# A change to a kernel

A Trainium2 kernel in raw Bass. Each change is traced through the code before it is run; then its result is given, and at the end why.

## The inputs

From the reference program:

~~~python
D_MODEL = 1024
BATCH = 1
SEQ = 512
DEPTH = 1
N_META = 16
HEAD_DIM = 64
SWA_Q_HEADS = D_MODEL // (2 * HEAD_DIM)
SWA_KV_HEADS = max(SWA_Q_HEADS // 4, 1)
SWA_GROUP = SWA_Q_HEADS // SWA_KV_HEADS
FOX_HEADS = D_MODEL // (2 * HEAD_DIM)
SWA_Q_W = SWA_Q_HEADS * HEAD_DIM
SWA_KV_W = SWA_KV_HEADS * HEAD_DIM
FOX_W = FOX_HEADS * HEAD_DIM
D_MIX = SWA_Q_W + FOX_W
OFF_QA = SWA_Q_W
OFF_KA = OFF_QA + SWA_KV_W
OFF_VA = OFF_KA + SWA_KV_W
OFF_QB = OFF_VA + FOX_W
OFF_KB = OFF_QB + FOX_W
OFF_VB = OFF_KB + FOX_W
D_PROJ = OFF_VB + FOX_HEADS
WINDOW = 128
BLOCK = 128
N_BUCKETS = 32
MAX_DISTANCE = 128
D_FF = -(-8 * D_MODEL // (3 * 256)) * 256
EPS = 1e-6
NEG_INF = -1e30
DEPTH_2 = 2
CONF_WIDTH = 512
CONF_KERNEL = 31
SC_WIDTH = 512
SC_KERNEL = 3
MLA_HEADS = 8
QK_NOPE = 64
QK_ROPE = 32
V_HEAD = 64
Q_LORA = 384
KV_LORA = 256
MLA_WIDTH = MLA_HEADS * V_HEAD
ROPE_THETA = 10000.0
Q_BLOCK = 128
N_BRANCH = 3
LN_EPS = 1e-5
RMS_EPS = 1e-6
ADA_SCALE = 0.5
def setup_inputs(seed=0):
    out = dict(first_inputs(seed))
    for name, value in second_inputs(seed + 1).items():
        if name != "x":
            out[name + "_2"] = value
    return out
def setup_inputs(seed=0):
    import zlib
    import numpy as np
    out = dict(_drawn_inputs(seed))
    spreads = {}
    factors = {'sinks': 8.0,
     'b_ada_2': 4.742,
     'conv_a_w_2': 3.335,
     'conv_a_b_2': 8.0,
     'ln_a_g_2': 8.0,
     'ln_a_b_2': 8.0,
     'w_a_out_2': 3.112,
     'q_norm_g_2': 8.0,
     'kv_norm_g_2': 8.0,
     'w_uq_2': 8.0,
     'w_ukv_2': 5.327,
     'w_c_out_2': 5.282}
    for name, (base, spread) in spreads.items():
        noise = np.random.default_rng([zlib.crc32(name.encode()), seed]).standard_normal(out[name].shape)
        drawn = base * np.exp(spread * noise) if base else spread * noise
        out[name] = __import__('jax').numpy.asarray(drawn.astype(out[name].dtype))
    for name, factor in factors.items():
        out[name] = (out[name] * factor).astype(out[name].dtype)
    return out
~~~

## The kernel

This version passes the check below. Parts that the changes do not touch are left out, as marked.

~~~python
import math
from contextlib import ExitStack
import numpy as np
import concourse.bass as bass
from concourse import mybir
ALU = mybir.AluOpType
ACT = mybir.ActivationFunctionType
AX = mybir.AxisListType
F32 = mybir.dt.float32
F32R = mybir.dt.float32r
I32 = mybir.dt.int32
P = 128
T = 512
NM = 16
D = 1024
KD = D // P
DH = 64
HEADS = 8
# ... lines 19 to 72 left out
        self.eng.wait_ge(self.sem, self.base + mark)
    def link(self, ins):
        self.need(self.mark(ins))
TF1, TF2 = 3 + NB + 1 + 3 + 6 + 6 + KF + KD - 1, 66
FILL1 = (5 + 3 + 4 + 4 + KF + 1, 4 + 3 + 4 + 4 + KF + 1)
FILL2 = 55
EARLY = KD // 2
SQ1, SQ2 = 4 * KD, 5 + 2 * KC + EARLY + KD
SPREADS1 = 4
SQUARES2 = 5 + KC + KD
NORM1, NORM2 = 4, 6
SP1, SP2 = 2 * KD, KD + 5 + 3 * KC + KD
OWN1, OWN2 = 134, 196
BATCHES = 2 * HEADS * 2
FOX_BATCHES = BATCHES // 2
# ... lines 88 to 96 stand in the diff
        t = i // KD
        return t, i % KD, KD, S_Q2 + t // 2, t % 2
    t = (i - n1) // 4
    return Q2_TILES + QA_TILES + t, (i - n1) % 4, 4, S_OF + t // 4, t % 4
def tiles_ended(j):
    return [dense_step(i)[0] for i in range(dense_until(j - 1), dense_until(j))
            if dense_step(i)[1] == dense_step(i)[2] - 1]
SPLITS = {j0 + k: (g, k) for j0, g in ((2, 8), (9, 9), (15, 10), (22, 11), (27, 12)) for k in range(4)}
def batch_head(j):
    return 2 * (j // 4) + j % 2
def batch_blocks(j):
    first = j // 2 % 2 == 0
    if j < FOX_BATCHES:
        return (0, 3) if first else (1, 2)
    return (0, 1) if first else (2, 3)
def batch_keys(j, b):
    return NM + P * (b + 1 if j < FOX_BATCHES else min(b, 1) + 1)
def batch_columns(j):
    first, second = batch_blocks(j)
    n1, n2 = batch_keys(j, first), batch_keys(j, second)
    c2 = T - NM if j < FOX_BATCHES and second == 3 else T
    return ((first, n1, 0, 0), (second, n2, c2, n1))
def batch_turned(j):
    first, second = batch_blocks(j)
    if j >= FOX_BATCHES:
# ... lines 122 to 125 left out
def program(nc, a, out):
    ctx = ExitStack()
    with ctx:
        base = (nc.sbuf_base + 31) // 32 * 32
        at = [base]
        def sb_at(name, shape, dt, offset):
            assert offset + 4 * int(np.prod(shape[1:])) <= nc.sbuf_usable_end // 32 * 32, name
            return nc.alloc_sbuf_tensor_at(name, shape, dt, offset=offset)
        def sb(name, shape, dt=F32, offset=None):
            if offset is not None:
                at[0] = offset
            t = sb_at(name, shape, dt, at[0])
            at[0] += (4 * int(np.prod(shape[1:])) + 31) // 32 * 32
            return t
# ... lines 140 to 144 left out
        Xh = sb_at("Xh", [P, KD, T], F32R, o_xh)
        o_xl = at[0]
        Xl1 = sb("Xl1", [P, KD, NM + T], F32R)
        Xf1 = sb_at("Xf1", [P, KD, NM + T], F32, o_xl)
        Xl = sb_at("Xl", [P, KD, T], F32R, o_xl)
        Xf = sb_at("Xf", [P, KD, T], F32, o_xl)
        o_wlo = at[0]
        w_raw = sb("w_raw", [P, NBUF, SLOT])
        w_lo = sb_at("w_lo", [P, NBUF, SLOT], F32R, o_wlo)
# ... lines 154 to 163 left out
        pos = sb_at("pos", [P, T], I32, at[0])
# ... lines 165 to 190 left out
        Qa = sb("Qa", [P, 4, T])
        o_kb = at[0]
        Kb = sb("Kb", [P, HEADS, NM + T])
        o_ka = at[0]
        at[0] += 4 * (NM + T)
        V = sb("V", [P, NB, 640])
        Vm = sb("Vm", [P, 640])
        y1 = sb_at("y1", [P, KD, T], F32, o_qb)
        o_fox = [in_phase(o_kb + 8 * (NM + T) * i) for i in range(4)]
        assert all(o + 8 * T <= o_kb + 8 * (NM + T) * (i + 1) for i, o in enumerate(o_fox))
        fox_h = [sb_at(f"fox_h{i}", [P, T], F32R, o_fox[i]) for i in range(4)]
        fox_l = [sb_at(f"fox_l{i}", [P, T], F32R, o_fox[i] + 4 * T) for i in range(4)]
# ... lines 203 to 210 left out
        PTm = sb("PTm", [P, 2, 2 * P], offset=o_p + 15040)
        o_end = at[0]
        brow = sb_at("brow", [P, HEADS, ROW], F32, o_qb)
        assert 4 * HEADS * ROW <= 4 * (HEADS + 4) * T
        tabb_hi = sb("tabb_hi", [33, HEADS, P], F32R, offset=o_p)
        o_hot = at[0]
        onehot = sb("onehot", [33, ROW])
        onehot_r = sb_at("onehot_r", [33, ROW], F32R, o_hot)
        tabb_lo = sb("tabb_lo", [33, HEADS, P], F32R)
        assert at[0] <= o_end
        cum_tri = sb("cum_tri", [P, NM + T], offset=o_end)
        metaT = sb("metaT", [P, KD, NM])
        sqm = sb("sqm", [P, KD, NM])
        accm = sb("accm", [P, NM])
        Rm = sb("Rm", [P, NM])
        wf = sb("wf", [P, KD, 8])
        wf_hi = sb("wf_hi", [P, KD, 8], F32R)
        wf_lo = sb("wf_lo", [P, KD, 8], F32R)
# ... lines 229 to 235 stand in the diff
        y = sb("y", [P, KD, T])
        act_h = sb("act_h", [P, 4, T], F32R)
        act_l = sb("act_l", [P, 4, T], F32R)
        ada_w = sb("ada_w", [P, 2, D])
        cact = sb("cact", [P, D])
        sgate = sb_at("sgate", [P, 2, T], F32, R0 + KF * 4 * T + 4 * D)
        ada_prod = sb("ada_prod", [P, D], offset=R0 + KF * 4 * T)
        Q = sb("Q", [P, HEADS, T], offset=R0)
        K = sb("K", [P, HEADS, T])
        Vc = sb("Vc", [P, NB, T])
        o_pc = at[0]
        Pc = sb("Pc", [P, tri(NB) * P])
        PTc = [sb("PTc0", [P, tri(NB) * P]), sb_at("PTc1", [P, tri(NB) * P], F32, o_sq + 4 * T)]
        o_yc = at[0]
# ... lines 250 to 282 left out
        def bank(b, n=T, p0=0, p1=P, c0=0):
            return ps[p0:p1, b * T + c0:b * T + c0 + n]
# ... lines 285 to 301 left out
        bank_read = [sem("bank_read0"), sem("bank_read1")]
# ... lines 303 to 337 left out
        pads_zero = sem("pads_zero")
# ... lines 339 to 345 left out
        s_full = sem("s_full")
# ... lines 347 to 350 left out
        pt_done = sem("pt_done")
# ... lines 352 to 388 left out
        def _(sp):
            for i in range(4):
                sp.dma_start(h[:, 2 * i:2 * i + 2, :], a["xT"][:, 2 * i:2 * i + 2, :]).then_inc(x_in[i], 16)
            def load(g):
                sp.dma_start(w_raw[:, g % NBUF, :], a["w"][g, :, :]).then_inc(w_landed[g % NBUF], 16)
            for g in range(N_SLOTS):
                if g >= NBUF:
                    sp.wait_ge(slot_done, g - NBUF + 1)
                load(g)
            for i in range(4):
                sp.wait_ge(ln_out, 2 * i + 2)
                sp.dma_start(out[:, 2 * i:2 * i + 2, :], h[:, 2 * i:2 * i + 2, :]).then_inc(out_done, 16)
            sp.wait_ge(out_done, 64)
        @block.gpsimd
# ... lines 403 to 409 stand in the diff
            pool.wait_ge(x_in[3], 16)
            for dst, src in ((mask, "mask"), (vec2, "vec2"), (ropec, "ropec"), (cum_tri, "cum_tri")):
                view = dst[:, :, :] if len(dst.shape) == 3 else dst[:, :]
                pool.dma_start(view, a[src]).then_inc(consts_in, 16)
            pool.dma_start(bfb[:, :], a["b_forget"].partition_broadcast(P)).then_inc(consts_in, 16)
            pool.dma_start(sinkb[:, :], a["sinks"].partition_broadcast(P)).then_inc(consts_in, 16)
            pool.dma_start(pos[:, :], a["positions"].partition_broadcast(P)).then_inc(pos_in, 16)
            def add_up(n, norm, tiles):
                if not (isinstance(norm, int) and norm == 0):
                    pool.wait_ge(consts_in, 16 * N_CONST)
                    pool.wait_ge(sum_full, norm)
                (first, s0, c0), (second, s1, c1) = tiles[:2]
                pool.wait_ge(s0, c0)
                pool.wait_ge(s1, c1)
                nc.gpsimd.tensor_tensor(acc[:, :], first, second, ALU.add).then_inc(sq_added, 2)
                for j, (src, ready, count) in enumerate(tiles[2:]):
# ... lines 426 to 430 left out
            for i in range(2):
                heads = slice(HEADS // 2 * i, HEADS // 2 * (i + 1))
# ... lines 433 to 436 left out
            nc.gpsimd.memset(Qb[DH:P, :, :], 0.0).then_inc(rows_zero, 1)
            def skew(dst, c0, n):
                src = scratch[:, c0:c0 + P * (ROW - 1)].rearrange("h (p r) -> p h r", r=ROW - 1)[:, :, 0:n]
# ... lines 440 to 446 left out
            pool.dma_start(Kb[64:65, :, :], cum[:, :]).then_inc(aug_in, 16)
# ... lines 448 to 457 left out
            for L in range(LAYERS):
# ... lines 459 to 466 left out
                nc.gpsimd.tensor_copy(K[DH:P, :, :], krope[DH:P, 0:1, :].to_broadcast([DH, HEADS, T])
# ... lines 468 to 478 left out
        def _(pe):
# ... lines 480 to 488 left out
            def keep_busy(n, o_, cols=P):
                for _ in range(n):
# ... lines 491 to 493 left out
            def w(g, c0, n=P):
                return w_hi[:, g % NBUF, c0:c0 + n], w_lo[:, g % NBUF, c0:c0 + n]
# ... lines 496 to 513 left out
            def token_sums(norm, n_added, late, b):
# ... lines 515 to 517 left out
                for t in range(NB):
                    last = nc.tensor.matmul(bank(b, 1, c0=t), acc[:, t * P:(t + 1) * P], ones[:, 0:1], start=t == 0,
                                            stop=not late and t == NB - 1)
                for i in late:
                    pe.wait_ge(sq_ready, KD * norm + i + 1)
                    for t in range(NB):
                        last = nc.tensor.matmul(bank(b, 1, c0=t), sq[:, i % 2, t * P:(t + 1) * P], ones[:, 0:1],
                                                start=False, stop=i == KD - 1 and t == NB - 1)
                last.then_inc(sum_full, 1)
            def spread(n, b):
                pe.wait_ge(diag_done, n)
                for t in range(NB):
                    last = nc.tensor.matmul(bank(b, P, c0=P * t), ones[:, :], tmp[:, 1, t * P:(t + 1) * P],
                                            start=True, stop=True)
                last.then_inc(r_spread, 1)
            def bias_row(hd):
# ... lines 534 to 538 left out
                for o_, c in ((bank(4, ROW_W), slice(0, ROW_W)), (bank(5, ROW_M), slice(ROW_W, ROW))):
# ... lines 540 to 542 left out
            HALF = (NM + T) // 2
            def joined(k, half):
                c = slice(HALF * half, HALF * (half + 1))
                return Xh1[:, k, c], Xl1[:, k, c]
            def keys_tile(g, j, first_row):
                wait_fill(fills, j)
                for k in range(KD):
# ... lines 550 to 552 left out
                    for half in range(2):
                        last = mm3(bank(2 * j + half, HALF), whi, wlo, *joined(k, half), k == 0, k == KD - 1)
# ... lines 555 to 557 left out
            def warm_up(n, b):
                for _ in range(n):
# ... lines 560 to 571 left out
            for k in range(KD):
                pe.wait_ge(lo_done, k + 1)
                split_ready(0, k // 2)
                for j in range(2):
                    whi, wlo = w(0, k * 2 * P + j * P)
                    for half in range(2):
                        last = mm3(bank(2 * j + half, HALF), whi, wlo, *joined(k, half), k == 0, k == KD - 1)
# ... lines 579 to 582 left out
            for half in range(2):
                for k in range(KD):
                    last = mm3(bank(B_O + half, HALF, 0, 8), wf_hi[:, k, :], wf_lo[:, k, :], *joined(k, half),
# ... lines 586 to 588 left out
            for t in range(NB):
                nc.tensor.transpose(bank(4, P, c0=P * t), va[:, NM + t * P:NM + (t + 1) * P], ident[:, :])
# ... lines 591 to 594 left out
            for t in range(NB):
                nc.tensor.transpose(bank(B_O, 8, c0=32 + 8 * t), cum[:, NM + t * P:NM + (t + 1) * P],
                                    ident[0:8, 0:8])
            nc.tensor.transpose(bank(B_O, 8, 0, NM, c0=32 + 8 * NB), cum[:, 0:NM], ident[0:8, 0:8]
# ... lines 599 to 603 left out
            for g in (3, 4):
                split_ready(g)
                for t in range(NB):
                    if g == 3 and t % 2 == 0:
                        pe.wait_ge(bank_read[t // 2], fills.f[t // 2].val())
                    for kk in range(4):
                        k = 4 * (g - 3) + kk
                        whi, wlo = w(g, kk * T, T)
                        c = slice(NM + t * P, NM + (t + 1) * P)
# ... lines 613 to 624 left out
                if g == 3:
# ... lines 626 to 629 left out
                    for t in range(NB):
                        last = nc.tensor.matmul(bank(B_ST, T - P * t, 0, 8, c0=P * t), ls[:, t, :],
                                                cum_tri[:, 0:T - P * t], start=False, stop=t == NB - 1)
                    last.then_inc(cum_full, 1)
            split_ready(5)
            for j in range(2):
                pe.wait_ge(v_read, 2 + j)
                pair_tile(5, j, fills, None, Xh1[:, :, NM:NM + T], Xl1[:, :, NM:NM + T], 1 - j
                          ).then_inc(tile_full if j == 0 else slot_done, 1)
            def buffer(j, c0, n, p1=P):
                return ps[0:p1, 2 * T * (1 + j % 2) + c0:2 * T * (1 + j % 2) + c0 + n]
            def fox_scores(j):
                hd = batch_head(j)
                for b, n, c0, _ in batch_columns(j):
                    q = Qb[:, hd, b * P:(b + 1) * P]
                    if b == 3:
                        nc.tensor.matmul(buffer(j, c0, NM), q, Kb[:, hd, 0:NM], start=True, stop=True)
                        last = nc.tensor.matmul(buffer(j, T, T), q, Kb[:, hd, NM:NM + T], start=True, stop=True)
# ... lines 648 to 676 stand in the diff
                for i, (_, _, _, r0) in enumerate(units):
                    nc.tensor.transpose(buffer(j, P * i, P, NM), Pr[:, j % 2, r0:r0 + NM], ident[:, :])
                r0_of = {b: r0 for b, _, _, r0 in units}
                for m_, (b, k) in enumerate(batch_turned(j)):
                    kk = k if j < FOX_BATCHES else k - max(b - 1, 0)
                    c = r0_of[b] + NM + P * kk
                    last = nc.tensor.transpose(buffer(j, 2 * P + P * m_, P), Pr[:, j % 2, c:c + P], ident[:, :])
                last.then_inc(t_full, 1)
            def values(j):
                if j % 4 == 1 and j >= 8:
                    pe.wait_ge(o_lo, j // 4 - 1)
                pe.wait_ge(pt_done, j + 1)
                first, second = batch_blocks(j)
                turned = batch_turned(j)
                def pair(x):
                    return x.rearrange("p (b q) -> p b q", b=2)
                heads = []
                for e in range(2):
                    hd = batch_head(j - 1 + e)
                    cols = slice(P + DH * hd, P + DH * (hd + 1)) if hd < HEADS else slice(DH * e, DH * (e + 1))
                    head = bank(B_O + j // 4 % 2, T, DH * e, DH * (e + 1)).rearrange("p (b q) -> p b q", b=NB)
                    both = head[:, first:second + 1:second - first, :]
                    heads.append((cols, head, both))
                for e, (cols, head, both) in enumerate(heads):
                    nc.tensor.matmul(both, Vm[:, cols], pair(PTm[:, e, :]), start=True, stop=False)
                m_ = 0
                while m_ < len(turned):
                    b, k = turned[m_]
                    n = 2 if m_ + 1 < len(turned) and turned[m_ + 1][1] == k else 1
                    c = slice(P * m_, P * (m_ + n))
                    m_ += n
                    for e, (cols, head, both) in enumerate(heads):
                        last = nc.tensor.matmul(both if n == 2 else head[:, b, :], V[:, k, cols],
                                                pair(PT[:, e, c]) if n == 2 else PT[:, e, c],
                                                start=False, stop=m_ == len(turned))
                last.then_inc(pv_done, 1)
# ... lines 713 to 715 left out
            def dense(until):
                nonlocal done
                for i in range(done, until):
                    tile, k, n, g, j = dense_step(i)
                    if k == 0:
                        split_ready(g)
                        wait_fill(fills, tile % 2)
                    if g < S_OF:
                        whi, wlo = w(g, k * 2 * P + j * P)
                        xh, xl = Xh1[:, k, NM:NM + T], Xl1[:, k, NM:NM + T]
                    else:
                        if tile == Q2_TILES + QA_TILES:
                            pe.wait_ge(o_lo, k + 1)
                        whi, wlo = w(g, k * T + j * P)
                        xh, xl = oh[k], ol[k]
                    last = mm3(bank(tile % 2), whi, wlo, xh, xl, k == 0, k == n - 1)
                    if k == n - 1:
                        last.then_inc(slot_done if j == (1 if g < S_OF else 3) else tile_full, 1)
                done = until
            def window_step(k, tiles):
                pe.wait_ge(o_lo, 4 + k + 1)
                for j in tiles:
                    if k == 0 and j < 2:
                        wait_fill(fills, j)
                    whi, wlo = w(S_OW, k * T + j * P)
# ... lines 741 to 766 stand in the diff
                window_step(k, (2, 3))
            window_step(3, range(4))
            for j in range(2):
                fills.f[j].add(1)
            split_ready(S_OW + 1)
            for j in range(4):
                pe.wait_ge(bank_read[j % 2], fills.f[j % 2].val(-1))
                fills.take(j % 2)
                for k in range(4):
                    whi, wlo = w(S_OW + 1, k * T + j * P)
                    last = mm3(bank(j), whi, wlo, oh[4 + k], ol[4 + k], k == 0, k == 3)
                last.then_inc(slot_done if j == 3 else tile_full, 1)
            def two_slots(g, ready, b0, norm=None):
                split_ready(g)
# ... lines 781 to 853 left out
            for L in range(LAYERS):
# ... lines 855 to 910 left out
                for hd in range(HEADS):
# ... lines 912 to 917 left out
                    for b in range(NB):
                        pe.wait_ge(p2_done, U0 + (NB * hd + b + 1))
                        for k in range(b + 1):
                            last = nc.tensor.transpose(bank(2 + b, P, c0=P * k),
# ... lines 922 to 929 left out
                    for b in range(NB):
                        for k in range(b + 1):
                            for e in range(2):
                                last = nc.tensor.matmul(bank(B_O, P, DH * e, DH * (e + 1), c0=P * b),
                                                        Vc[:, k, DH * (hd - 1 + e):DH * (hd + e)],
# ... lines 935 to 949 left out
                for br, (yh, yl) in enumerate(((yc_h, yc_l), (yb_h, yb_l))):
# ... lines 951 to 974 left out
                def block_sums(b, src, start, stop=False):
                    for t in range(NB):
                        last = nc.tensor.matmul(bank(b, 1, c0=t), src[:, t * P:(t + 1) * P], ones[:, 0:1],
# ... lines 978 to 989 left out
                for i in range(2):
                    pe.wait_ge(diag_done, SPREADS1 + 2 * L + i + 1)
                    for t in range(NB):
                        last = nc.tensor.matmul(bank(B_O + i, P, c0=P * t), ones[:, :], tmp[:, i, t * P:(t + 1) * P],
# ... lines 994 to 999 left out
        def _(sc):
            def act_(o_, i_, f, **kw):
                return nc.scalar.activation(o_, i_, f, **kw)
            def slot_hi(g, part=None):
# ... lines 1004 to 1008 left out
                c = slice(0, SLOT) if part is None else slice(part * SLOT // 4, (part + 1) * SLOT // 4)
                last = act_(w_hi[:, g % NBUF, c], w_raw[:, g % NBUF, c], ACT.Copy)
# ... lines 1011 to 1018 left out
            def hi(dst, n, k, src=None):
                sc.wait_ge(t_ready, n + 1)
                act_(dst, tmp[:, k % 2, :] if src is None else src, ACT.Copy).then_inc(hi_done, 1)
# ... lines 1022 to 1033 left out
            def bias_row(hd):
                sc.wait_ge(brow_full, hd + 1)
                act_(brow[:, hd, 0:ROW_W], bank(4, ROW_W), ACT.Copy)
                act_(brow[:, hd, ROW_W:ROW], bank(5, ROW_M), ACT.Copy).then_inc(brow_done, 1)
# ... lines 1038 to 1042 left out
            for j in range(KD):
                sc.wait_ge(x_in[j // 2], 16)
                square(h[:, j, :], j, j)
                if j == 1:
                    sc.wait_ge(meta_in, 32)
                    act_(sqm[:, :, :], metaT[:, :, :], ACT.Square, scale=D ** -0.5).then_inc(meta_sq, 1)
                    act_(wf_hi[:, :, :], wf[:, :, :], ACT.Copy).then_inc(wf_ready, 1)
                if j == 5:
                    sc.wait_ge(meta_full, 1)
                    act_(Rm[:, :], bank(B_O, NM), ACT.Sqrt, bias=eps[:, 0:1]).then_inc(meta_rt, 1)
            slot_hi(0, 0)
            token_root(0, B_ST)
            for part in range(1, 4):
                slot_hi(0, part)
            for j in range(KD):
                hi(Xh1[:, j, :], j, j, Xf1[:, j, :])
# ... lines 1059 to 1070 stand in the diff
            slot_hi(2)
            sc.wait_ge(logits_full, 1)
            act_(cum[:, 0:HALF], bank(B_O, HALF, 0, 8), ACT.Copy)
            act_(cum[:, HALF:2 * HALF], bank(B_ST, HALF, 0, 8), ACT.Copy).then_inc(logits_read, 1)
            def keys_read(s, j):
                full(tf, s, j == 1)
                for e in range(2):
                    hd = 4 * (s - 1) + 2 * j + e
                    for half in range(2):
                        last = act_(Kb[0:DH, hd, HALF * half:HALF * (half + 1)],
                                    bank(2 * j + half, HALF, DH * e, DH * (e + 1)), ACT.Copy)
                last.then_inc(bank_read[j], 1)
            bias_row(0)
            keys_read(1, 0)
            bias_row(1)
# ... lines 1086 to 1107 left out
            act_(Vm[0:NM, P:P + T], bank(4, T, 0, NM), ACT.Copy).then_inc(bank_read[0], 1)
            def queries_read(hd0, b):
                for e in range(2):
                    last = act_(Qb[0:DH, hd0 + e, :], bank(b, T, DH * e, DH * (e + 1)), ACT.Copy, scale=-0.125)
# ... lines 1112 to 1119 left out
            def exps(j):
                k0 = 2 * (j % 2)
                base = 2 * T * (1 + j % 2)
                sc.wait_ge(max_done, j + 1)
                if j >= 2:
                    sc.wait_ge(t_full, j - 1)
                if j >= FOX_BATCHES:
                    i = batch_head(j) - HEADS
                    hs = i // 2 + 4 * (i % 2)
                    act_(esink[:, k0:k0 + 2], nmax[:, k0:k0 + 2], ACT.Exp, bias=sinkb[:, hs:hs + 1]
                         ).then_inc(sink_done, 1)
                for i, (_, n, c0, r0) in enumerate(batch_columns(j)):
                    act_(Pr[:, j % 2, r0:r0 + n], ps[:, base + c0:base + c0 + n], ACT.Exp, scale=-1.0,
                         bias=nmax[:, k0 + i:k0 + i + 1], accum_out=rsum[:, k0 + i:k0 + i + 1]).then_inc(exp_done, 1)
            def turned_copy(j):
                c = 2 * T * (1 + j % 2)
                n = P * len(batch_turned(j))
                sc.wait_ge(t_full, j + 1)
                if j >= 2:
                    sc.wait_ge(pv_done, j // 2)
                act_(PT[:, j % 2, 0:n], ps[:, c + 2 * P:c + 2 * P + n], ACT.Copy)
                act_(PTm[0:NM, j % 2, :], ps[0:NM, c:c + 2 * P], ACT.Copy).then_inc(pt_done, 1)
            def out_hi(i):
                sc.wait_ge(pv_done, 2 * (i + 1))
                if i == 4:
                    sc.wait_ge(slot_done, S_OF)
                act_(oh[i], bank(B_O + i % 2), ACT.Copy).then_inc(o_hi, 1)
            def dense_read(t):
                last = t % 2 == 1 if t < Q2_TILES + QA_TILES else (t - Q2_TILES - QA_TILES) % 4 == 3
                g = S_Q2 + t // 2 if t < Q2_TILES + QA_TILES else S_OF + (t - Q2_TILES - QA_TILES) // 4
                full(tf, g, last)
                if t < Q2_TILES:
                    queries_read(4 + 2 * t, t % 2)
                elif t < Q2_TILES + QA_TILES:
                    act_(Qa[:, t - Q2_TILES, :], bank(t % 2), ACT.Copy, scale=-0.125).then_inc(bank_read[t % 2], 1)
                else:
# ... lines 1156 to 1172 stand in the diff
                for j in range(4):
                    full(tf, s, j == 3)
                    n = 4 * (s - S_OW) + j
                    sc.wait_ge(bank_read[j % 2], FILL1[j % 2] - KF - 4 + n // 2)
                    square(y1[:, n, :], KD + n, n)
                    if n == 2:
                        slot_hi(S_GU)
                    if n == 4:
                        slot_hi(S_GU + 1)
            token_root(1, B_ST)
            for j in range(KD):
                sc.wait_ge(t_ready, KD + j + 1)
                act_(Xh[:, j, :], h[:, j, :], ACT.Identity, scale=vec1[:, 2 * KD + j:2 * KD + j + 1]
                     ).then_inc(hi_done, 1)
# ... lines 1187 to 1190 left out
            act_(R[:, :], bank(B_O), ACT.Copy).then_inc(r_copied, 1)
            sc.wait_ge(c_in, 16)
            act_(cact[:, :], cact[:, :], ACT.Silu).then_inc(cact_done, 1)
            def down_hi(q):
                if q >= 2:
                    sc.wait_ge(slot_done, q + (S_DOWN - 1))
                for kk in range(2):
                    act_(act_h[:, 2 * (q % 2) + kk, :], act[:, 2 * q + kk, :], ACT.Copy).then_inc(ah_done, 1)
# ... lines 1199 to 1227 left out
            for L in range(LAYERS):
# ... lines 1229 to 1239 left out
                for k in range(5):
# ... lines 1241 to 1245 left out
                    act_(lat[:, k, :], bank(LAT_BANK[k]), ACT.Copy).then_inc(bank_read[k % 2], 1)
# ... lines 1247 to 1253 left out
                act_(krope[96:P, 0, :], krope[64:96, 0, :], ACT.Copy).then_inc(kpe_both, 1)
# ... lines 1255 to 1266 left out
                for j in range(4):
                    full(tf, G + L_UKV, False)
                    for e in range(2):
                        last = act_(K[0:DH, 2 * j + e, :], bank(j, T, DH * e, DH * (e + 1)), ACT.Copy,
                                    scale=-MLA_SCALE)
                    last.then_inc(bank_read[j % 2], 1)
                for t in range(NB):
                    full(tf, G + L_UKV, t == NB - 1)
                    act_(Vc[:, t, :], bank(VC_BANK[t]), ACT.Copy).then_inc(bank_read[t % 2], 1)
# ... lines 1276 to 1287 left out
                for hd in range(HEADS):
# ... lines 1289 to 1296 left out
                    for b in range(NB):
# ... lines 1298 to 1300 left out
                        act_(PTc[hd % 2][:, P * tri(b):P * tri(b + 1)], bank(2 + b, P * (b + 1)), ACT.Copy
# ... lines 1302 to 1307 left out
                for s in range(8):
# ... lines 1309 to 1311 left out
                    act_(btmp[:, s % 2, :], bank(0), ACT.Copy if s < 4 else ACT.Silu).then_inc(bank_read[0], 1)
# ... lines 1313 to 1315 left out
                def scale_h(j):
                    if L == 0:
                        act_(h[:, j, :], h[:, j, :], ACT.Copy, scale=DEEPNORM_ALPHA).then_inc(h_scaled, 1)
# ... lines 1319 to 1357 left out
                for s in range(2):
                    next_hi(L_M + 17 + s)
                    tf.add(3)
                    for j in range(4 * s, 4 * s + 4):
                        sc.wait_ge(t_ready, split0 + (KD + 17 + j + 1))
                        act_(Xh[:, j, :], m[:, j, :], ACT.Copy).then_inc(hi_done, 1)
# ... lines 1364 to 1386 left out
        def _(ve):
# ... lines 1388 to 1395 left out
            def slot_lo(g, part=None):
                if g >= N_SLOTS:
                    return
                ve.wait_ge(w_hi_done, 4 * g + (4 if part is None else part + 1))
                c = slice(0, SLOT) if part is None else slice(part * SLOT // 4, (part + 1) * SLOT // 4)
                last = tt(w_lo[:, g % NBUF, c], w_raw[:, g % NBUF, c], w_hi[:, g % NBUF, c], ALU.subtract)
                last.then_inc(w_lo_done, 4 if part is None else 1)
# ... lines 1403 to 1405 left out
            def split(items, n0, k0):
                for i, (pre, _, _) in enumerate(items):
# ... lines 1408 to 1458 left out
            for part in range(2):
                slot_lo(0, part)
            ve.wait_ge(r_spread, 1)
            for j in range(KD):
                stt(Xf1[:, j, NM:NM + T], h[:, j, :], vec1[:, j:j + 1], bank(5), ALU.mult, ALU.mult).then_inc(t_ready, 1)
                if j:
                    rest(j - 1, 0, Xh1[:, j - 1, :], Xl1[:, j - 1, :], src=Xf1[:, j - 1, :])
                if 1 <= j < 3:
                    slot_lo(0, j + 1)
            rest(KD - 1, 0, Xh1[:, KD - 1, :], Xl1[:, KD - 1, :], src=Xf1[:, KD - 1, :])
            slot_lo(1)
            ve.wait_ge(tables_in, 16 * 3)
            own.link(ts(ntab[:, :], tab[:, :], -1.0, None, ALU.mult))
            nc.vector.tensor_copy(onehot_r[:, :], onehot[:, :])
            for hd in range(HEADS):
                t = ts(tabb_hi[:, hd, :], ones[0:33, :], ntab[:, hd:hd + 1], None, ALU.mult)
            own.link(t)
            for hd in range(HEADS):
                last = stt(tabb_lo[:, hd, :], ones[0:33, :], ntab[:, hd:hd + 1], tabb_hi[:, hd, :],
# ... lines 1478 to 1484 stand in the diff
            ts(nsink[:, :], sinkb[:, :], -1.0, None, ALU.mult).then_inc(nsink_done, 1)
            slot_lo(2)
            nc.vector.memset(Kb[64:66, :, :], 1.0)
            ve.wait_ge(f_full, 1)
            for t in range(NB):
                last = tt(fx[:, t, :], bank(B_O, 8, c0=32 + 8 * t), bfb[:, :], ALU.add)
            last.then_inc(f_biased, 1)
            tt(fx[0:NM, NB, :], bank(B_O, 8, 0, NM, c0=32 + 8 * NB), bfb[0:NM, :], ALU.add).then_inc(f_biased, 1)
            ve.wait_ge(f_log, 1)
            stt(ls[:, :, :], fx[:, :, :], 0.0, fa[:, :, :], ALU.min, ALU.subtract).then_inc(ls_done, 1)
            slot_lo(3)
            slot_lo(4)
            slot_lo(5)
            ang, cnt = sq[:, 0, :], sq[:, 1, :]
# ... lines 1499 to 1521 left out
            nc.vector.memset(rope_q[0:DH, :], 1.0).then_inc(ada_done, 1)
            slot_lo(6)
            slot_lo(7)
            def maxima(j):
                k0 = 2 * (j % 2)
                base = 2 * T * (1 + j % 2)
                ve.wait_ge(s_full, j + 1)
                for i, (b, n, c0, _) in enumerate(batch_columns(j)):
                    if j < FOX_BATCHES:
                        add, first = mask[:, 384 - P * b:384 - P * b + n], 3e38
                    else:
                        hd = batch_head(j) - HEADS
                        hs = hd // 2 + 4 * (hd % 2)
                        add, first = (bias1 if b else bias0)[:, hs, :], nsink[:, hs:hs + 1]
                    s = ps[:, base + c0:base + c0 + n]
                    last = nc.vector.tensor_tensor_reduce(s, s, add, 1.0, first, ALU.add, ALU.min,
                                                          nmax[:, k0 + i:k0 + i + 1])
                last.then_inc(max_done, 1)
            def normed(j):
                k0 = 2 * (j % 2)
                k = slice(k0, k0 + 2)
                if j >= FOX_BATCHES:
                    ve.wait_ge(exp_done, 2 * j + 2)
                    ve.wait_ge(sink_done, j - FOX_BATCHES + 1)
                    own.link(tt(rsum[:, k], rsum[:, k], esink[:, k], ALU.add))
                    own.link(nc.vector.reciprocal(rinv[:, k], rsum[:, k]))
                for i, (_, n, _, r0) in enumerate(batch_columns(j)):
                    c = slice(k0 + i, k0 + i + 1)
                    if j < FOX_BATCHES:
                        ve.wait_ge(exp_done, 2 * j + i + 1)
                        own.link(nc.vector.reciprocal(rinv[:, c], rsum[:, c]))
                    p = Pr[:, j % 2, r0:r0 + n]
                    last = ts(p, p, rinv[:, c], None, ALU.mult)
                last.then_inc(p_done, 1)
            def out_lo(i):
# ... lines 1557 to 1573 stand in the diff
                if j == 1:
                    ve.wait_ge(sum_full, 1)
                    tt(acc[:, :], sq[:, 0, :], sq[:, 1, :], ALU.add).then_inc(sq_added, 2)
                else:
                    ve.wait_ge(sq_added, KD + j)
                    tt(acc[:, :], acc[:, :], sq[:, j % 2, :], ALU.add).then_inc(sq_added, 1)
            tf.n = TF1 - (KD - 1) - KF - (S_GU - S_OW) * 3
            for s in range(S_OW, S_GU):
                for j in range(4):
                    full(tf, s, j == 3)
                    n = 4 * (s - S_OW) + j
                    tt(y1[:, n, :], bank(j), y1[:, n, :], ALU.add).then_inc(bank_read[j % 2], 1)
                    if n > 1:
                        add_y_square(n - 1)
                    if n == 2:
                        slot_lo(S_GU)
                    if n == 5:
                        slot_lo(S_GU + 1)
# ... lines 1592 to 1613 left out
            for part in range(2):
                slot_lo(S_GU + 2, part)
            token_roots(2)
            for part in range(2, 4):
                slot_lo(S_GU + 2, part)
# ... lines 1619 to 1631 left out
            for t in range(KF):
# ... lines 1633 to 1635 left out
                if t:
                    slot_lo(S_GU + t + 2)
# ... lines 1638 to 1647 left out
            for q in range(1, KF // 2):
                slot_lo(S_DOWN + q + 1)
# ... lines 1650 to 1677 left out
            for part in range(2):
                slot_lo(SLOTS1 + 1, part)
# ... lines 1680 to 1682 left out
            for j in range(KD):
# ... lines 1684 to 1690 left out
                if 1 <= j < 3:
                    slot_lo(SLOTS1 + 1, j + 1)
# ... lines 1693 to 1695 left out
            for L in range(LAYERS):
# ... lines 1697 to 1702 left out
                def next_lo(s):
                    slot_lo(G + s)
# ... lines 1705 to 1880 left out
                for s in range(4):
                    next_lo(L_WO + s + 1)
                    for j in range(2):
# ... lines 1884 to 1901 left out
                        if jj == EARLY + 2:
# ... lines 1903 to 1905 left out
                            slot_lo(SLOTS1 + SLOTS2 * (L + 1) + 1)
# ... lines 1907 to 1969 left out
def _slot(*parts):
    flat = [np.concatenate(tiles, axis=2).reshape(P, -1) for tiles in parts]
    flat = np.concatenate(flat, axis=1)
    return np.pad(flat, ((0, 0), (0, SLOT - flat.shape[1])))
def _stream(x):
# ... lines 1975 to 1989 left out
    heads = [np.concatenate([r(DH * i, DH), r(DH * (4 + i), DH)]) for i in range(4)]
# ... lines 1991 to 2001 left out
    for l in range(LAYERS):
# ... lines 2003 to 2018 left out
        nope = [_tile(ukv, np.concatenate([r(256 * i, DH), r(256 * i + 128, DH)])) for i in range(4)]
        v = _tile(ukv, np.concatenate([r(128 * hd + DH, DH) for hd in range(8)]))
# ... lines 2021 to 2083 left out
~~~

## The check

Each version is built for the chip and then run in the instruction-level simulator with its race detector on. The run must end, and the outputs must be finite and agree with the reference within bounds. A version can fail by a data race, a semaphore race, a deadlock, NaN or inf, wrong values, a read of memory that it has not written, or a refusal by the build. The simulator fills memory that was never written with NaN and refuses most reads of bytes that still belong to an earlier tile.

## Change 1, to the kernel above

~~~diff
--- before.py
+++ after.py
@@ -88,9 +88,14 @@
 S_Q2, S_QA, S_OF, S_OW = 6, 7, 9, 11
 Q2_TILES, QA_TILES, OF_TILES = 2, 4, 8
 DENSE_STEPS = KD * (Q2_TILES + QA_TILES) + 4 * OF_TILES
-FIRST_STEPS = 7
+FIRST_STEPS, MID_STEPS = 7, 2
+PAIRS = BATCHES // 2
 def dense_until(j):
-    return FIRST_STEPS + -(-(j + 1) * (DENSE_STEPS - FIRST_STEPS) // BATCHES)
+    def after_pair(p):
+        return FIRST_STEPS + -(-(p + 1) * (DENSE_STEPS - FIRST_STEPS) // PAIRS)
+    if j % 2 or j == BATCHES - 2:
+        return after_pair(j // 2)
+    return after_pair(j // 2 - 1) + MID_STEPS
 def dense_step(i):
     n1 = KD * (Q2_TILES + QA_TILES)
     if i < n1:
@@ -229,7 +234,7 @@
         fx = sb("fx", [P, NB + 1, 8])
         fa = sb("fa", [P, NB + 1, 8])
         ls = sb("ls", [P, NB + 1, 8])
-        Ka = [sb_at("Ka0", [P, NM + T], F32, o_ka), sb("Ka1", [P, NM + T])]
+        Ka = sb_at("Ka", [P, NM + T], F32, o_ka)
         cum = sb("cum", [8, NM + T], offset=o_p + 10816)
         ncum = sb("ncum", [8, NM + T], offset=o_p + 10816 + 2112)
         act = sb("act", [P, KF, T], offset=R0)
@@ -403,7 +408,7 @@
         def _(pool):
             pool.dma_start(ident[:, :], a["ident"]).then_inc(first_in, 16)
             pool.dma_start(vec1[:, :], a["vec1"]).then_inc(first_in, 16)
-            for i, pad in enumerate((Vm[:, :], PTm[:, :, :], Ka[0][DH:P, :], Ka[1][0:DH, :], Kb[DH:P, :, :])):
+            for i, pad in enumerate((Vm[:, :], PTm[:, :, :], Kb[DH:P, :, :])):
                 if i:
                     pool.wait_ge(pads_zero, i)
                 nc.gpsimd.memset(pad, 0.0).then_inc(pads_zero, 1)
@@ -648,29 +653,35 @@
                     else:
                         last = nc.tensor.matmul(buffer(j, c0, n), q, Kb[:, hd, 0:n], start=True, stop=True)
                 return last
-            def swa_scores(j):
-                i, kv = (j - FOX_BATCHES) // 4, j % 2
-                for b, n, c0, _ in batch_columns(j):
-                    q = Qa[:, i, b * P:(b + 1) * P]
-                    if b < 2:
-                        last = nc.tensor.matmul(buffer(j, c0, n), q, Ka[kv][:, 0:n], start=True, stop=True)
-                    else:
-                        nc.tensor.matmul(buffer(j, c0, NM), q, Ka[kv][:, 0:NM], start=True, stop=True)
-                        last = nc.tensor.matmul(buffer(j, c0 + NM, 2 * P), q,
-                                                Ka[kv][:, NM + P * (b - 1):NM + P * (b + 1)], start=True, stop=True)
-                return last
-            def scores(j):
-                if j >= 2:
-                    pe.wait_ge(pt_done, j - 1)
-                if j == 4:
+            def window_scores(p):
+                i = (p - PAIRS // 2) // 2
+                units = batch_columns(2 * p)
+                for u, (b, n, c0, _) in enumerate(units):
+                    pieces = [(c0, slice(0, n))] if b < 2 else \
+                        [(c0, slice(0, NM)), (c0 + NM, slice(NM + P * (b - 1), NM + P * (b + 1)))]
+                    for c, keys in pieces:
+                        for e in range(2):
+                            r = slice(DH * e, DH * (e + 1))
+                            last = nc.tensor.matmul(buffer(2 * p + e, c, keys.stop - keys.start),
+                                                    Qa[r, i, b * P:(b + 1) * P], Ka[r, keys], start=True, stop=True)
+                            if u == 1 and c != c0 or u == 1 and len(pieces) == 1:
+                                last.then_inc(s_full, 1)
+            def scores(p):
+                if p:
+                    pe.wait_ge(pt_done, 2 * p)
+                if p == 2:
                     pe.wait_ge(bank_read[1], q1_fill)
-                if j == FOX_BATCHES // 2:
+                if p == PAIRS // 4:
                     for b in range(2):
                         pe.wait_ge(bank_read[b], q2_fills[b])
-                if j >= FOX_BATCHES and j % 4 == 0:
-                    i = (j - FOX_BATCHES) // 4
+                if p >= PAIRS // 2 and p % 2 == 0:
+                    i = (p - PAIRS // 2) // 2
                     pe.wait_ge(bank_read[i % 2], qa_fills[i])
-                (fox_scores if j < FOX_BATCHES else swa_scores)(j).then_inc(s_full, 1)
+                if p < PAIRS // 2:
+                    for j in (2 * p, 2 * p + 1):
+                        fox_scores(j).then_inc(s_full, 1)
+                else:
+                    window_scores(p)
             def transposes(j):
                 pe.wait_ge(p_done, j + 1)
                 units = batch_columns(j)
@@ -741,26 +752,26 @@
                     last = mm3(bank(j), whi, wlo, oh[4 + k], ol[4 + k], k == 0, k == 3)
                     if k == 3:
                         last.then_inc(slot_done if j == 3 else tile_full, 1)
-            pe.wait_ge(pads_zero, 5)
+            pe.wait_ge(pads_zero, 3)
             pe.wait_ge(cum_done, 2)
             pe.wait_ge(aug_in, 32)
             pe.wait_ge(v_read, 1 + NB)
             pe.wait_ge(bank_read[0], fills.f[0].val())
             q1_fill = fills.f[1].val()
             scores(0)
-            scores(1)
             dense(dense_until(-1))
-            for j in range(BATCHES):
-                transposes(j)
-                dense(dense_until(j))
-                if j + 2 < BATCHES:
-                    scores(j + 2)
-                if j == BATCHES - 1:
+            for p in range(PAIRS):
+                transposes(2 * p)
+                transposes(2 * p + 1)
+                dense(dense_until(2 * p))
+                if p + 1 < PAIRS:
+                    scores(p + 1)
+                else:
                     split_ready(S_OW)
                     window_step(0, (0, 1))
                     window_step(1, (0, 1))
-                if j % 2:
-                    values(j)
+                values(2 * p + 1)
+                dense(dense_until(2 * p + 1))
             assert done == DENSE_STEPS
             window_step(2, (0, 1))
             for k in range(3):
@@ -1059,12 +1070,9 @@
             slot_hi(1)
             HALF = (NM + T) // 2
             full(tf, 0, False)
-            sc.wait_ge(pads_zero, 5)
-            for kv in range(2):
-                r = slice(DH * kv, DH * (kv + 1))
-                act_(Ka[kv][r, 0:HALF], bank(0, HALF, DH * kv, DH * (kv + 1)), ACT.Copy)
-                last = act_(Ka[kv][r, HALF:2 * HALF], bank(1, HALF, DH * kv, DH * (kv + 1)), ACT.Copy)
-            last.then_inc(bank_read[0], 1)
+            sc.wait_ge(pads_zero, 3)
+            act_(Ka[:, 0:HALF], bank(0, HALF), ACT.Copy)
+            act_(Ka[:, HALF:2 * HALF], bank(1, HALF), ACT.Copy).then_inc(bank_read[0], 1)
             full(tf, 0, True)
             act_(va[:, 0:HALF], bank(2, HALF), ACT.Copy).then_inc(bank_read[1], 1)
             act_(va[:, HALF:2 * HALF], bank(3, HALF), ACT.Copy).then_inc(va_copied, 1)
@@ -1156,17 +1164,23 @@
                     act_(y1[:, t - Q2_TILES - QA_TILES, :], bank(t % 2), ACT.Copy).then_inc(bank_read[t % 2], 1)
             sc.wait_ge(aug_in, 32)
             act_(warm[:, :], eps[:, 0:1], ACT.Exp)
-            exps(0)
-            for j in range(BATCHES):
-                if j + 1 < BATCHES:
-                    exps(j + 1)
-                turned_copy(j)
+            def after_batch(j):
                 for t in tiles_ended(j):
                     dense_read(t)
                 if j in SPLITS:
                     slot_hi(*SPLITS[j])
-                if j % 4 == 0 and j:
-                    out_hi(j // 4 - 1)
+            exps(0)
+            exps(1)
+            for p in range(PAIRS):
+                turned_copy(2 * p)
+                turned_copy(2 * p + 1)
+                after_batch(2 * p)
+                if p + 1 < PAIRS:
+                    exps(2 * p + 2)
+                    exps(2 * p + 3)
+                after_batch(2 * p + 1)
+                if p % 2 == 0 and p:
+                    out_hi(p // 2 - 1)
             out_hi(7)
             act_(warm[:, :], eps[:, 0:1], ACT.Sqrt)
             for s in range(S_OW, S_GU):
@@ -1478,7 +1492,7 @@
                            ALU.mult, ALU.subtract)
             last.then_inc(tabb_done, 1)
             ve.wait_ge(va_turned, 1)
-            ve.wait_ge(pads_zero, 5)
+            ve.wait_ge(pads_zero, 3)
             nc.vector.tensor_copy(V[:, :, 0:P], bank(4).rearrange("p (k q) -> p k q", k=NB))
             nc.vector.tensor_copy(Vm[0:NM, 0:P], bank(5, P, 0, NM)).then_inc(v_read, 1)
             ve.wait_ge(consts_in, 16 * N_CONST)
@@ -1557,17 +1571,21 @@
                 ve.wait_ge(o_hi, i + 1)
                 tt(ol[i], bank(B_O + i % 2), oh[i], ALU.subtract).then_inc(o_lo, 1)
             maxima(0)
-            for j in range(BATCHES):
-                normed(j)
-                if j + 1 == FOX_BATCHES:
+            maxima(1)
+            for p in range(PAIRS):
+                normed(2 * p)
+                normed(2 * p + 1)
+                if p + 1 == PAIRS // 2:
                     ve.wait_ge(bias_in, 64)
                     ve.wait_ge(nsink_done, 1)
-                if j + 1 < BATCHES:
-                    maxima(j + 1)
-                if j - 1 in SPLITS:
-                    slot_lo(*SPLITS[j - 1])
-                if j % 4 == 1 and j > 4:
-                    out_lo(j // 4 - 1)
+                if p + 1 < PAIRS:
+                    maxima(2 * p + 2)
+                    maxima(2 * p + 3)
+                for j in (2 * p - 2, 2 * p - 1):
+                    if j in SPLITS:
+                        slot_lo(*SPLITS[j])
+                if p % 2 == 0 and p > 1:
+                    out_lo(p // 2 - 1)
             out_lo(7)
             def add_y_square(j):
                 ve.wait_ge(sq_ready, KD + j + 1)
~~~

### Trace

1. The hunks, in order.
 - Constants: `MID_STEPS = 2`, `PAIRS = 16`, and a new `dense_until`.
 - `Ka` becomes one [128, 528] tensor instead of two.
 - `pads_zero` drops from five memsets to three.
 - PE scores: `window_scores(p)` uses 64-row operands; `scores(p)` covers two batches (buffers in banks 2-3 and 4-5, `s_full`, `pt_done`).
 - PE main loop runs by pairs (`t_full`, `pv_done`, `w_lo_done` through `split_ready`).
 - ACT: two full-height copies into `Ka`; the exps/turned_copy loop runs by pairs, with `after_batch`.
 - DVE: the `pads_zero` wait becomes 3; the maxima/normed loop runs by pairs, with the `slot_lo(*SPLITS[j])` and `out_lo` calls moved.

2. Dense schedule. `after_pair(p)` = 7 + ceil(73(p+1)/16): p=-1 gives 7, 0 gives 12, 1 gives 17, 5 gives 35, 8 gives 49, 15 gives 80. Even batches end at the previous pair's value plus 2: 9, 14, 19, and so on; j=30 gives 80. The sequence never decreases and ends at `DENSE_STEPS` = 48+32 = 80, so `assert done == DENSE_STEPS` holds.

3. `Ka`. Do keys and queries still match by rows? `heads` puts head i in rows 0-63 and head 4+i in rows 64-127. Bank 0/1 rows 64-127 formerly went to `Ka[1]` rows 64-127, and the copy now moves both halves whole. `Ka[r, keys]` with r of e equals the old product without its zero half. Every byte read is written by the two `act_` copies, whose `bank_read[0]` increment is covered by `pe.wait_ge(bank_read[0], fills.f[0].val())`. Closed.

4. Row tiles. Can e=0 and e=1 meet in one PSUM bank? The Trainium skill (PSUM page) says two row tiles writing one bank collide. `buffer(2p+e, ...)` puts e=0 in banks 2-3 and e=1 in banks 4-5, so no. The pieces are also within a bank: c0 = 0 or 512, widths 144, 272, or 16 and 256. The `then_inc` condition: for blocks (0,1), u=1 has one piece, giving two increments; for (2,3), u=1 has the second piece with c != c0, again two. `s_full` rises by 2 per pair, e=0 first, and matmuls complete in program order (the skill's tensor page). Closed.

5. `pads_zero`: three memsets, waits of 3 in PE, ACT and DVE. Closed.

6. Buffer reuse. `scores(p)` waits `pt_done` ≥ 2p, both old buffers copied. `exps(j)` waits `t_full` ≥ j-1, so `Pr[:, j%2]` is free. `nmax` columns are rewritten by `maxima(2p+2)` after `normed(2p)` waited `exp_done` ≥ 4p+2. `turned_copy(2p)` and `(2p+1)` both wait `pv_done` ≥ p, met by `values(2p-1)`. `rsum` and `esink` are rewritten only after `t_full`, which follows `p_done`. Closed.

7. Cycles through `out_lo`. For even p, DVE waits `o_hi` ≥ p/2; ACT issues `out_hi(p//2-1)` after `after_batch(2p+1)`, which reads tiles ended by `dense(2p+1)`. Does that dense need anything later on DVE? `values(2p+1)` needs `o_lo` ≥ p/2-1, supplied in iteration p-2. Tile 6 needs `o_lo` 1 at step 48 (batch 17), 2 and 3 at steps 49-50 (batch 18), 4 at step 51 (batch 19); `out_lo(3)` is issued in iteration 8. No cycle there.

8. Weight splits against dense use. DVE's `slot_lo` for j in (2p-2, 2p-1) follows `maxima(2p+3)`, which needs `scores(p+1)`, placed after `dense(2p)`. Slot 8 (splits 2-5) ends in iteration 3 and is first used at step 32, batch 11. Slot 9 (9-12) ends in iteration 7, first used at step 48, batch 17. Slot 10 (15-18) ends in iteration 10, first used at step 64, batch 25. Slot 11 (22-25) ends in iteration 13, used at p=15. All in time. `NBUF` is in a left-out line; with three buffers, slots 6 and 7 finish (steps 15 and 31, batches 3 and 10) before splits 9 and 15 need them.

9. Slot 12. `SPLITS` has `(27, 12)` with k 0..3: batches 27, 28, 29, 30. ACT's `after_batch(30)` in p=15 issues `slot_hi(12, 3)`. Does DVE issue `slot_lo(12, 3)`? The loop is `for j in (2 * p - 2, 2 * p - 1)`: p=14 gives 26, 27; p=15 gives 28, 29. p stops at 15, so j=30 is never visited. Before the change `slot_lo(*SPLITS[j - 1])` ran to j=31 and reached 30. After the loop come `out_lo(7)` and the y1 loop, which splits only `S_GU` and `S_GU + 1`. One quarter of slot 12's low part is never written, and `w_lo_done` stays one short.

10. Consequence. Each full slot adds 4, each part 1; `split_ready`'s body is left out, but its part argument in `split_ready(0, k // 2)` agrees with a wait for 4g + part + 1 on the cumulative `w_lo_done`. At `split_ready(S_OW + 1)` the count needed is 52 and only 51 come from slots 0-12. Does PE stop there for good? The S_OW tiles finish in `window_step(3, range(4))` before it, so DVE reaches n == 2 and `slot_lo(S_GU)` lifts the count to 55. PE then goes on and reads `w_lo` columns for k=3 of slot 12 holding an older slot's low part. From there every slot g is released only when the first part of slot g+1 is done.

11. The end of that lag. `slot_lo` returns at once for `g >= N_SLOTS`, so no slot follows the last. The total is 4·N_SLOTS - 1, while the last slot's readiness needs 4·N_SLOTS. PE waits there for ever, and perhaps earlier where a next slot's split depends on the present slot's results. `out_done` is never reached.

12. Other effects of the gap: `w_lo` there was written by an earlier slot, ordered long before, so no race or unwritten read follows from it. The stale correction is small and finite, but the run does not end.

13. Ranking: certain on every schedule is the missing increment of `w_lo_done`, which leaves a PE wait unmet. The wrong low part of slot 12 comes earlier but shows only in outputs that the run never finishes. The forecast is a hang; the remaining doubt is the unseen body of `split_ready`.

Verdict before the run: it deadlocks (chance of passing: 3 in 100).

### Result

The version read memory that it had not written, or went out of bounds.

~~~text
RuntimeError: Attempt to read data for sbuf tensor w_lo_57 (id: 14) accessed memory that's potentially conflicting with
  - w_raw_56 (line 138, 
~~~

## Trying a fix

Step 9 found it: batch 30's `slot_lo(12, 3)` is never issued. Hence `w_lo_57` (id 14) is read where the overlaid `w_raw_56` still owns the bytes; line 138 belongs to `w_raw_56`, and the message is cut there. The quarter must precede the `S_GU` split.

~~~diff
--- before.py
+++ after.py
@@ -1587,4 +1587,7 @@
                 if p % 2 == 0 and p > 1:
                     out_lo(p // 2 - 1)
+            for j in (BATCHES - 2, BATCHES - 1):
+                if j in SPLITS:
+                    slot_lo(*SPLITS[j])
             out_lo(7)
             def add_y_square(j):
~~~

After the loop the two batches left over are visited, so j=30 supplies the last quarter and `w_lo_done` reaches 52 for slots 0 to 12. The wait is for `slot_hi(12, 3)`, which ACT issues before `out_hi(7)` and which needs nothing from `out_lo(7)`, so no cycle arises. No space is added. A later race or unseen bound hidden by the early stop remains possible, but the printed waits give no sign of one. Chance of passing: 87 in 100.

The patched version passed the check.

The pass confirms that the missing quarter was the reported fault and that no second fault showed behind it. The patch cures: `slot_lo(12, 3)` is issued once, since batch 31 is not in `SPLITS`, and the pairing stays whole. The forecast's count of 52 and the need to precede the `S_GU` split rest on the left-out body of `split_ready`, read as a cumulative wait. The pass settles nothing about a chip.

## Why change 1 failed

By the message, bytes last filled as `w_raw` may not be read as `w_lo`: `o_wlo = at[0]` puts both at one address, and `slot_lo` converts in place. Before the change `slot_lo(*SPLITS[j - 1])` ran to j=31 and covered batch 30. By the code, a chip would be harmed too: PE would add the product of the whole raw weight where only its small remainder belongs. Not run on a chip.

The trace in hindsight. Step 9 found the missing call, but steps 10 and 12 went wrong about its bytes. Step 10 said PE reads "an older slot's low part"; step 12 said "no race or unwritten read follows". Both assumed that `w_lo` has storage of its own. The printed `o_wlo = at[0]`, `w_raw = sb("w_raw", ...)` and `sb_at("w_lo", ..., o_wlo)` show the overlay, and the DMA of slot 12 into `w_raw` replaces any older low part. The stale term is then the full raw weight, not the "small" correction of step 12.

Step 10 itself let PE pass slot 12's wait and read there, so the read precedes the hang of step 11. Step 13 nevertheless ranked the later hang first, treating the read as visible only in outputs. The hang stays plausible but was not seen, since the simulator stopped at the read. Step 10 is also loose where it says that slot g is released by "the first part of slot g+1": a slot converted whole adds its four increments at once, after all its bytes are converted.

To carry over. When a loop that converts data in place is regrouped into pairs, list the indices it visits at the last trip against the table it serves. For any skipped index, look up which tensors share the address before naming the symptom.
